# A change to a kernel

A Trainium2 kernel in Tile for eight cores. Each change is traced through the code before it is run; then its result is given, and at the end why.

## The inputs

From the reference program:

~~~python
D_MODEL = 1024
BATCH = 1
SEQ = 256
DEPTH = 1
CHUNK = 64
N_META = 16
EPS = 1e-6
DN_HEADS = 8
DN_HEAD_DIM = 128
DN_QK = DN_HEADS * DN_HEAD_DIM
DN_V = DN_HEADS * DN_HEAD_DIM
CONV_WIDTH = 4
GLA_HEADS = 4
GLA_KEY_DIM = 128
GLA_VAL_DIM = 256
GLA_QK = GLA_HEADS * GLA_KEY_DIM
GLA_V = GLA_HEADS * GLA_VAL_DIM
GLA_RANK = 16
GLA_TAU = 16.0
N_GROUPS = 8
EXPERTS_PER_GROUP = 8
N_EXPERTS = N_GROUPS * EXPERTS_PER_GROUP
TOP_K = 2
D_EXPERT = 512
MOE_BLOCK = 256
IN_SPLITS = (DN_QK, DN_QK, DN_V, DN_V, DN_HEADS, DN_HEADS,
             GLA_QK, GLA_QK, GLA_V, GLA_V, GLA_RANK, D_MODEL, D_MODEL)
D_IN = sum(IN_SPLITS)
kernel_name = 'streaming_hybrid_deltanet_gla_hmoe'
_drawn_inputs = setup_float32
def setup_float32(seed: int = 0) -> dict:
    key = jax.random.key(0)
    ks = jax.random.split(key, 24)
    def nrm(k, shape, scale):
        return jax.random.normal(k, shape, jnp.float32) * scale
    def gain(k, shape):
        return 1.0 + 0.05 * jax.random.normal(k, shape, jnp.float32)
    dt = jnp.exp(jax.random.uniform(ks[5], (DEPTH, DN_HEADS), jnp.float32,
                                    minval=float(np.log(1e-3)), maxval=float(np.log(1e-1))))
    return {
        'x': nrm(ks[0], (BATCH, SEQ, D_MODEL), 1.0),
        'meta_tokens': nrm(ks[1], (N_META, D_MODEL), 1.0),
        'norm_mix': gain(ks[2], (DEPTH, D_MODEL)),
        'w_in': nrm(ks[3], (DEPTH, D_MODEL, D_IN), D_MODEL ** -0.5),
        'conv_dn': nrm(ks[4], (DEPTH, CONV_WIDTH, DN_QK * 2 + DN_V), CONV_WIDTH ** -0.5),
        'a_log': jnp.log(jax.random.uniform(ks[6], (DEPTH, DN_HEADS), jnp.float32, minval=1.0, maxval=16.0)),
        'dt_bias': dt + jnp.log(-jnp.expm1(-dt)),
        'norm_head_dn': gain(ks[7], (DEPTH, DN_HEAD_DIM)),
        'w_proj_dn': nrm(ks[8], (DEPTH, DN_V, D_MODEL), DN_V ** -0.5),
        'w_alpha': nrm(ks[9], (DEPTH, GLA_RANK, GLA_QK), GLA_RANK ** -0.5),
        'b_alpha': nrm(ks[10], (DEPTH, GLA_QK), 0.1),
        'norm_head_gla': gain(ks[11], (DEPTH, GLA_VAL_DIM)),
        'w_proj_gla': nrm(ks[12], (DEPTH, GLA_V, D_MODEL), GLA_V ** -0.5),
        'w_out': nrm(ks[13], (DEPTH, D_MODEL, D_MODEL), D_MODEL ** -0.5),
        'norm_ffn': gain(ks[14], (DEPTH, D_MODEL)),
        'w_group': nrm(ks[15], (DEPTH, D_MODEL, N_GROUPS), D_MODEL ** -0.5),
        'b_group': nrm(ks[16], (DEPTH, N_GROUPS), 0.01),
        'w_router': nrm(ks[17], (DEPTH, D_MODEL, N_EXPERTS), D_MODEL ** -0.5),
        'b_router': nrm(ks[18], (DEPTH, N_EXPERTS), 0.01),
        'w1': nrm(ks[19], (DEPTH, N_EXPERTS, D_MODEL, D_EXPERT), D_MODEL ** -0.5),
        'w3': nrm(ks[20], (DEPTH, N_EXPERTS, D_MODEL, D_EXPERT), D_MODEL ** -0.5),
        'w2': nrm(ks[21], (DEPTH, N_EXPERTS, D_EXPERT, D_MODEL), D_EXPERT ** -0.5),
        'norm_final': gain(ks[22], (D_MODEL,)),
    }
def setup_float32(seed=0):
    import zlib
    import numpy as np
    out = dict(_drawn_inputs(seed))
    spreads = {}
    factors = {'b_group': 5.026, 'b_router': 13.187, 'norm_head_gla': 2.69}
    for name, (base, spread) in spreads.items():
        noise = np.random.default_rng([zlib.crc32(name.encode()), seed]).standard_normal(out[name].shape)
        drawn = base * np.exp(spread * noise) if base else spread * noise
        out[name] = __import__('jax').numpy.asarray(drawn.astype(out[name].dtype))
    for name, factor in factors.items():
        out[name] = (out[name] * factor).astype(out[name].dtype)
    return out
def setup_inputs():
    return {k: jnp.asarray(v).astype(jnp.bfloat16) for k, v in setup_float32(0).items()}
~~~

## The kernel

This version passes the check below. Parts that the changes do not touch are left out, as marked.

~~~python
import numpy as np
from concourse import bass, mybir
from concourse.libnrt import PhysicalAddress, get_dma_mask_from_physical, logical_to_physical_core_id
F32 = mybir.dt.float32
BF = mybir.dt.bfloat16
HF = mybir.dt.float16
U32 = mybir.dt.uint32
I32 = mybir.dt.int32
AF = mybir.ActivationFunctionType
OP = mybir.AluOpType
AX = mybir.AxisListType
ALLC = ("core_a", "core_b", "hbm")
D = 1024
EPS = 1e-6
CAP = 64
GROUPS = [list(range(8))]
DUMP = None
def input_shard_spec():
    return {
        "a_log": (None, ALLC),
        "dt_bias": (None, ALLC),
        "w_alpha": (None, None, ("core_a", "core_b")),
# ... lines 23 to 33 left out
ARENA_BYTES = 194 * 1024
class Arena:
    def __init__(self, pool, size):
        self.pool, self.holes, self.held = pool, [(0, size)], {}
    def tile(self, shape, dt, name, top=False):
        n = mybir.dt.size(dt)
        for d in shape[1:]:
            n *= d
        n = -(-n // 32) * 32
        holes = list(enumerate(self.holes))
        for i, (o, sz) in holes[::-1] if top else holes:
            if sz >= n:
                if top:
                    self.holes[i:i + 1] = [(o, sz - n)] if sz > n else []
                    o = o + sz - n
                else:
                    self.holes[i:i + 1] = [(o + n, sz - n)] if sz > n else []
                t = self.pool.tile(shape, dt, name=name, offset=o)
                assert name not in self.held, name
# ... lines 53 to 55 left out
    def free(self, *names):
        for nm in names:
            self.holes.append(self.held.pop(nm))
        self.holes.sort()
        merged = []
        for o, n in self.holes:
            if merged and merged[-1][0] + merged[-1][1] == o:
                merged[-1] = (merged[-1][0], merged[-1][1] + n)
            else:
                merged.append((o, n))
        self.holes = merged
    def room(self, n):
        return any(sz >= n for _, sz in self.holes)
def _consts():
    i = np.arange(128)
    J, I = i[:, None], i[None, :]
    x = J ^ I
    lev = np.where(J < I, np.floor(np.log2(np.maximum(x, 1))), -1)
    return {
        "id": J == I,
        "ui": J <= I,
        "gm": (J <= I) & (J // 64 == I // 64),
        "levT": lev.T,
    }
def kernel(tc, ins, outs):
# ... lines 81 to 83 left out
    V, S, G, T = nc.vector, nc.scalar, nc.gpsimd, nc.tensor
    out = outs[0]
    sq = nc.sync
    L = 272
    OFF = [0, 16, 144]
    NN = [16, 128, 128]
    es = contextlib.ExitStack()
    with es:
        cp = es.enter_context(tc.tile_pool(name="const", bufs=1))
        ps = es.enter_context(tc.tile_pool(name="ps", bufs=7, space=bass.MemoryType.PSUM))
        psy = es.enter_context(tc.tile_pool(name="psy", bufs=1, space=bass.MemoryType.PSUM))
        mp = Arena(es.enter_context(tc.tile_pool(name="arena", bufs=1)), ARENA_BYTES)
        def bank(dt=F32):
            return ps.tile([128, 512 if dt == F32 else 1024], dt, tag="b", name="bk")
        def nosync(inst, *after):
            for a in after:
                tc.add_manual_dep(inst.ins, a.ins.name, mybir.DependencyInfo(mybir.DependencyClass.NoSync, mybir.DependencyReason.DATA), reason="issue order")
            return inst
        x_t = mp.tile([128, 2, D], BF, name="x_t")
        x_m = mp.tile([16, D], BF, name="x_m")
        xin = ins["x"]
        for t in range(2):
            sq.dma_start(out=x_t[:, t, :], in_=xin[0, t * 128:(t + 1) * 128, :])
        S.dma_start(out=x_m[:], in_=ins["meta_tokens"][:, :])
        rwa = cp.tile([8, 128], BF, name="rwa")
        rwc = cp.tile([12, 128], BF, name="rwc")
        S.dma_start(out=rwa[0:8, :], in_=ins["norm_mix"][0, :].rearrange("(k p) -> k p", p=128))
# ... lines 111 to 113 left out
        cb = cp.tile([128, len(cnames), 128], BF, name="cb")
        G.dma_start(out=cb[:].rearrange("p a b -> p (a b)"), in_=ctab[:, :])
        Cb = {n: cb[:, k, :] for k, n in enumerate(cnames)}
        pid = nc.sync.partition_id()
        gpid = nc.gpsimd.partition_id()
        vpid = nc.vector.partition_id()
        W = {}
        flight = []
        def paced(dma, nq=2, ahead=4):
            end = flight[-1][1] if flight else 0
            done = [d for d, e_ in flight if e_ <= end - ahead]
            if done:
                tc.add_manual_dep(dma.ins, done[-1].ins.name, mybir.DependencyInfo(mybir.DependencyClass.Sync, mybir.DependencyReason.DATA), reason="pacing")
            flight.append((dma, end + nq))
        def late(inst):
            return tc.keep_in_program_order(inst)
        def wload(name, off, n):
            w = mp.tile([128, 8, n], BF, name="w_" + name)
            paced(sq.dma_start(out=w[:], in_=ins["w_in"][0, :, bass.ds(off, n)].rearrange("(k p) c -> p k c", p=128)))
            W[name] = w
        hg = pid // 2
        wload("k", 1024 + pid * 128, 128)
        wload("q", pid * 128, 128)
        wload("v", 2048 + pid * 128, 128)
        wload("gq", 4112 + hg * 128, 128)
        wload("gk", 4624 + hg * 128, 128)
        wload("gv", 5136 + hg * 256, 256)
        wload("z", 3072 + pid * 128, 128)
        wload("r", 6160 + pid * 128, 128)
        wload("gd", 7200 + pid * 128, 128)
        wload("gg", 8224 + pid * 128, 128)
        w_p = mp.tile([128, 8, 256], BF, name="w_p")
        for lo_, nm in ((0, "w_proj_dn"), (64, "w_proj_gla")):
            paced(sq.dma_start(out=w_p[lo_:lo_ + 64], in_=ins[nm][0].rearrange("(h q r) c -> q h (r c)", h=8, r=2)), 1)
        w_o = mp.tile([128, 8, 128], BF, name="w_o")
        paced(sq.dma_start(out=w_o[:], in_=ins["w_out"][0].rearrange("(k p) c -> p k c", p=128)))
        x_s = mp.tile([128, 2, 128], BF, name="x_s")
        V.tensor_copy(x_s[:], x_t[:, :, bass.ds(vpid * 128, 128)])
        w_ab = mp.tile([128, 8, 2], BF, name="w_ab")
        w_16 = mp.tile([128, 8, 16], BF, name="w_16")
        w_al = cp.tile([16, 128], BF, name="w_al")
        rwb = cp.tile([12, 128], BF, name="rwb")
        ald = cp.tile([128, 2], BF, name="ald")
        w_r = cp.tile([128, 72], BF, name="w_r")
        b_r = cp.tile([128, 72], BF, name="b_r")
        g_fin = cp.tile([128, 512], BF, name="g_fin")
        pidc = cp.tile([128, 1], F32, name="pidc")
        ranks = nc.inline_tensor(np.arange(8, dtype=np.float32)[:, None], name="ranks")
        w_lr = mp.tile([128, 8, 16], BF, name="w_lr")
# ... lines 163 to 187 left out
        def stream(limit=96, reserve=0, after=None):
            while todo and limit:
                nm, e, q0 = todo[0]
                if (nm, e) not in we:
                    if not mp.room(8192 + reserve):
                        break
                    we[nm, e] = mp.tile([128, 8, 512] if nm != "w2" else [128, 4, D], BF, name="%s_%d" % (nm, e), top=True)
# ... lines 195 to 197 left out
                while n < most and limit and todo and todo[0][:2] == (nm, e):
                    todo.pop(0)
                    n, limit = n + 1, limit - 1
                m = w.shape[1] // 4
                sl_ = slice(q0 * m, (q0 + n) * m)
                dma = sq.dma_start(out=w[:, sl_], in_=ins[nm][0, e].rearrange("(k p) f -> p k f", p=128)[:, sl_])
                if after is not None:
                    tc.add_manual_dep(dma.ins, after.ins.name, mybir.DependencyInfo(mybir.DependencyClass.Sync, mybir.DependencyReason.DATA), reason="behind the exchange")
# ... lines 206 to 209 left out
        epsc = cp.tile([128, 1], F32, name="epsc")
        V.memset(epsc[:], EPS)
        onesb = cp.tile([128, 128], BF, name="onesb")
        V.memset(onesb[:], 1.0)
        onesf = cp.tile([128, 128], F32, name="onesf")
        V.memset(onesf[:], 1.0)
        idb = Cb["id"]
        idh = cp.tile([128, 128], HF, name="idh")
        V.tensor_copy(idh[:], idb)
        C = {}
        for n in ("id", "ui"):
            C[n] = cp.tile([128, 128], F32, name="f_" + n)
            V.tensor_copy(C[n][:], Cb[n])
            C[n] = C[n][:]
        lm = cp.tile([128, 7, 128], BF, name="lm")
        usb = cp.tile([128, 128], BF, name="usb")
        V.tensor_tensor(usb[:], Cb["ui"], Cb["id"], OP.subtract)
        seg = cp.tile([128, L], F32, name="seg")
# ... lines 228 to 230 left out
        qd2 = mp.tile([128, 2, 2, 128], HF, name="qd2")
        V.memset(qd2[:], 0.0)
        iof = cp.tile([128, 64], F32, name="iof")
        G.iota(iof[:], [[1, 64]], base=0, channel_multiplier=0, allow_small_or_imprecise_dtypes=True)
        slot = cp.tile([128, 8], F32, name="slot")
# ... lines 236 to 238 left out
        def exp_(o, i, **kw):
            return S.activation(o, i, AF.Exp, **kw)
        def ln1p_(o, i):
            return S.activation(o, i, AF.Ln, bias=1.0)
        def sigmoid_(o, i):
            exp_(o, i, scale=-1.0)
            ln1p_(o, o)
            exp_(o, o, scale=-1.0)
        def rsqrt_(o, i, scale, n=128):
            S.activation(o, i, AF.Ln, scale=scale, bias=epsc[:n, :])
            return exp_(o, o, scale=-0.5)
        XT = [x_m[:, :], x_t[:, 0, :], x_t[:, 1, :]]
        junk = cp.tile([128, D], BF, name="junk")
        hT = mp.tile([128, 8, L], HF, name="hT")
        xn = mp.tile([128, 3, D], HF, name="xn")
        st = mp.tile([128, 3, 2], F32, name="st")
        ENG = mybir.EngineType
        ms = tc.manual_schedule(engines={ENG.PE, ENG.Activation, ENG.DVE, ENG.Pool})
        ms.__enter__()
        jkm = mp.tile([16, D], BF, name="jkm")
# ... lines 259 to 265 left out
        cola = cp.tile([128, 20], F32, name="cola")
# ... lines 267 to 269 left out
        for k in range(8):
# ... lines 271 to 274 left out
            if k % 2:
                V.tensor_scalar(hT[:, k, :], tp[:, 0:L], cola[:, k:k + 1], None, OP.mult)
            else:
                S.activation(hT[:, k, :], tp[:, 0:L], AF.Copy, scale=cola[:, k:k + 1])
        for l in range(7):
# ... lines 280 to 284 left out
        def projT(w, m=128, lo=0):
            p = bank()
            for k in range(8):
                T.matmul(p[0:m, 0:L - lo], w[:, k, 0:m], hT[:, k, lo:L], start=(k == 0), stop=(k == 7))
            return p
        def ft(name, n=L, dt=F32):
            return mp.tile([128, n], dt, name=name)
        xc, y, sg, sil, sqq, ri = {}, {}, {}, {}, {}, {}
        for nm in "kqv":
            xc[nm] = ft("xc" + nm, 3 + L)
            V.memset(xc[nm][:, 0:3], 0.0)
            y[nm], sg[nm] = ft("y" + nm), ft("sg" + nm)
            sil[nm] = ft("sil" + nm, L, HF if nm == "v" else F32)
            if nm != "v":
                sqq[nm], ri[nm] = ft("sqq" + nm, L, BF), ft("ri" + nm)
        CS = {"q": 0, "k": 1, "v": 2}
        def evac0(nm, p):
            S.copy(xc[nm][:, 3:], p[:, 0:L])
        def evac1(nm, p):
            S.activation(y[nm][:], p[:, 0:L], AF.Copy, scale=cwf[:, CS[nm], 3:4])
        def conv(nm):
            for j in range(3):
                V.scalar_tensor_tensor(y[nm][:], xc[nm][:, j:j + L], cwf[:, CS[nm], j:j + 1], y[nm][:], OP.mult, OP.add)
        def sig_steps(o, i):
            return [lambda: exp_(o, i, scale=-1.0), lambda: ln1p_(o, o), lambda: exp_(o, o, scale=-1.0)]
        def ssq(nm):
            p = bank()
            T.matmul(p[:, 0:L], onesb[:], sqq[nm][:], start=True, stop=True)
            return p
        ab = mp.tile([128, 3, 2], F32, name="ab")
        V.memset(ab[:], 0.0)
        gcc = mp.tile([128, 3], F32, name="gcc")
        V.memset(gcc[:], 0.0)
        pz, zst = {}, {}
        szr = mp.tile([128, 2, 2, 128], F32, name="szr")
        zr = mp.tile([128, 2, 256], F32, name="zr")
        def zproj(t):
            pz[t] = bank()
            for j, nm in ((0, "z"), (1, "r")):
                for k in range(8):
                    T.matmul(pz[t][:, j * 128:(j + 1) * 128], hT[:, k, OFF[t + 1]:OFF[t + 1] + 128], W[nm][:, k, :], start=(k == 0), stop=(k == 7))
        def zevac(t):
            S.copy(zr[:, t, :], pz[t][:, 0:256])
            th = ft("thz%d" % t, 256)
            zst[t] = sig_steps(th[:], zr[:, t, :]) + [
                lambda: G.tensor_tensor(szr[:, t].rearrange("p a b -> p (a b)"), th[:], zr[:, t, :], OP.mult)]
# ... lines 331 to 356 left out
        aldf = mp.tile([128, 1], F32, name="aldf")
        V.tensor_copy(aldf[:], ald[:, 1:2])
        xa = mp.tile([128, 3], F32, name="xa")
# ... lines 360 to 362 left out
        beta = mp.tile([128, 3], F32, name="beta")
        nea = mp.tile([128, 1], F32, name="nea")
        ax_ = mp.tile([128, 3], F32, name="ax_")
        gg = mp.tile([128, 3], F32, name="gg")
# ... lines 367 to 387 left out
        for t in range(3):
            n = NN[t]
            gb[t] = mp.tile([n, 128], F32, name="gb%d" % t)
# ... lines 391 to 406 left out
        ngc = mp.tile([128, 3], F32, name="ngc")
# ... lines 408 to 412 left out
        for t in (1, 2, 0):
            n = NN[t]
            de = mp.tile([n, n], F32, name="de%d" % t)
# ... lines 416 to 422 left out
        lrT = mp.tile([16, L], HF, name="lrT")
# ... lines 424 to 429 left out
        A = {}
        for t in (1, 2, 0):
            n = NN[t]
            A[t] = mp.tile([n, n], HF, name="A%d" % t)
            V.scalar_tensor_tensor(A[t][0:n, 0:n], pkk[t][0:n, 0:n], beta[0:n, t:t + 1], des[t][0:n, 0:n], OP.mult, OP.mult)
        ams = {}
        def amask(e, t, l0, l1):
            n = NN[t]
            am = mp.tile([n, l1 - l0, n], HF, name="am%d_%d" % (t, l0))
            e.tensor_tensor(am[0:n], A[t][0:n, 0:n].unsqueeze(1).to_broadcast([n, l1 - l0, n]), lm[0:n, l0:l1, 0:n], OP.mult)
            for l in range(l0, l1):
                ams[t, l] = am[0:n, l - l0, :]
        amask(V, 1, 0, 1)
        amask(V, 2, 0, 1)
        amask(V, 0, 0, 4)
        amask(G, 1, 1, 2)
        amask(G, 2, 1, 2)
        for l in range(2, 7):
            amask(G, 1, l, l + 1)
            amask(G, 2, l, l + 1)
        tp = bank(BF)
        T.transpose(tp[:, 0:12], rwb[:], idb[0:12, 0:12])
        colb = cp.tile([128, 12], F32, name="colb")
        V.tensor_copy(colb[:], tp[:, 0:12])
        tp = bank(BF)
        for r in range(2):
            for h in range(2):
                T.transpose(tp[h * 64:(h + 1) * 64, r * 12:(r + 1) * 12], rwb[:, r:128:2], idb[0:12, 0:12])
        colh = cp.tile([128, 2], F32, name="colh")
        for h in range(2):
            V.tensor_copy(colh[h * 64:(h + 1) * 64, :], tp[h * 64:(h + 1) * 64, 0:24].rearrange("p (r c) -> p r c", r=2)[:, :, 8 + h])
        DC = {}
        def level_a(lv):
            st_ = {"lv": lv, "ts": [t for t in (1, 2, 0) if 1 << lv < NN[t]], "nd": {}, "p": {}}
            for t in st_["ts"]:
                n = NN[t]
                st_["nd"][t] = mp.tile([n, 2, n], HF, name="D%d_%d" % (t, lv))
                st_["p"][t] = bank(HF if lv == 0 else F32)
                if lv == 0:
                    T.transpose(st_["p"][t][0:n, 0:n], ams[t, 0], idh[0:n, 0:n])
                else:
                    T.matmul(st_["p"][t][0:n, 0:n], ams[t, lv], DC[t][0:n, 0, :], start=True, stop=True)
            return st_
        def level_b(st_):
            lv = st_["lv"]
            st_["Q"] = {}
            for t in st_["ts"]:
                n = NN[t]
                if lv == 0:
                    V.tensor_tensor(st_["nd"][t][0:n, 1, :], idb[0:n, 0:n], ams[t, 0], OP.subtract)
                else:
                    q = mp.tile([n, n], HF, name="Q%d_%d" % (t, lv))
                    S.copy(q[0:n, 0:n], st_["p"][t][0:n, 0:n])
                    st_["Q"][t] = q
        def level_c(st_):
            lv = st_["lv"]
            for t in st_["ts"]:
                n = NN[t]
                nd = st_["nd"][t]
                if lv == 0:
                    V.tensor_tensor(nd[0:n, 0, :], idb[0:n, 0:n], st_["p"][t][0:n, 0:n], OP.subtract)
                else:
                    dc, q = DC[t], st_["Q"][t]
                    p1 = bank()
                    T.matmul(p1[0:n, 0:n], dc[0:n, 1, :], q[0:n, 0:n], start=True, stop=True)
                    if 2 << lv >= n:
                        V.tensor_tensor(nd[0:n, 0, :], dc[0:n, 0, :], p1[0:n, 0:n], OP.subtract)
                    else:
                        T.matmul(p1[0:n, n:2 * n], q[0:n, 0:n], dc[0:n, 1, :], start=True, stop=True)
                        V.tensor_tensor(nd[0:n], dc[0:n], p1[0:n, 0:2 * n].rearrange("p (a b) -> p a b", a=2), OP.subtract)
            DC.update(st_["nd"])
        class Gather:
            def __init__(self, *dst):
                self.dst = dst
                self.es = contextlib.ExitStack()
                self.cc = self.es.enter_context(tc.collective(replica_groups=GROUPS, shared_outs=[d for d in dst if d is not None], sems=len(dst)))
            def to_first(self, i, src):
                for arm in tc.SwitchCoreId([ENG.Pool], n=128):
                    rank = arm.logical % 8
                    chip = [logical_to_physical_core_id(arm.logical - rank + r, arm.node_id_4) for r in range(8)]
                    first = PhysicalAddress.from_phys(chip[0], node_id=arm.node_id_4)
                    masks = [get_dma_mask_from_physical(c, chip[0]) for c in chip]
                    self.cc.remote_dma(self.dst[i][:, :, :, rank, :], src, remote_sem=self.cc.sems[i], pid=first.pnc,
                                       routing_id=first.rid, dma_engine_mask=masks[rank])
                    if rank == 0:
                        self.cc.wait_inc(self.cc.sems[i], sum(bin(m).count("1") for m in masks), acquire=[self.dst[i]])
            def send(self, *parts):
                incs = []
                for i, s_ in parts:
                    how = {"rearrange": "R p S f -> S p R f"} if i in (4, 6, 8, 10) else {"repeat": "R p a f -> S p a R f" if i == 11 else "R p f -> S p R f"}
                    incs.append(self.cc.remote_dma_broadcast_einops(self.dst[i], s_, remote_sem=self.cc.sems[i], **how))
                for (i, _), inc in zip(parts, incs):
                    self.cc.wait_inc(self.cc.sems[i], inc, acquire=[self.dst[i]])
        lv = level_a(0)
        level_b(lv)
        zproj(0)
        level_c(lv)
        qnT = ft("qnT", L, HF)
        V.scalar_tensor_tensor(qnT[:], sil["q"][:], 128.0 ** -0.5, ri["q"][:], OP.mult, OP.mult)
        conv("v")
        mp.free(*[a + b for a in ("xc", "y", "sg", "sil", "sqq", "ri", "w_") for b in "kq"], "w_v", "x_t", "x_m", "xn", "gb0", "gb1", "gb2", "de0", "de1", "de2")
        G1 = mp.tile([128, 8, 512], HF, name="G1")
        G2 = mp.tile([128, 8, 256], HF, name="G2")
        G3 = mp.tile([128, 8, 202], F32, name="G3")
        GY = mp.tile([128, 4, 8, 64], HF, name="GY")
        S4 = mp.tile([128, 4, 8, 2], BF, name="S4")
        OB = mp.tile([128, 2, 2, 8, 64], BF, name="OB")
        pla = bank()
        T.matmul(pla[:, 0:L], w_al[:], lrT[:], start=True, stop=True)
        la, lab, bb = ft("la"), ft("lab"), ft("bb")
        zevac(0)
        zst[0][0]()
        lv = level_a(1)
        S.activation(lab[:], pla[:, 0:L], AF.Abs, bias=colb[:, 10:11])
        level_b(lv)
        V.tensor_scalar(la[:], pla[:, 0:L], colb[:, 10:11], None, OP.add)
        zproj(1)
        exp_(lab[:], lab[:], scale=-1.0)
        level_c(lv)
        ln1p_(lab[:], lab[:])
        a1, a2, a3 = sig_steps(sg["v"][:], y["v"][:])
        zst[0][1]()
        lv = level_a(2)
        level_b(lv)
        zevac(1)
        zst[1][0]()
        a1()
        V.scalar_tensor_tensor(la[:], la[:], 0.0, lab[:], OP.min, OP.subtract)
        pgm = bank()
        for k in range(8):
            T.matmul(pgm[0:16, 0:256], hT[:, k, 0:16], W["gv"][:, k, :], start=(k == 0), stop=(k == 7))
        level_c(lv)
        V.tensor_tensor_scan(bb[:], seg[:], la[:], 0.0, OP.mult, OP.add)
        a2()
        pgv = {}
        lv = level_a(3)
        level_b(lv)
        zst[0][2]()
        zst[0][3]()
        a3()
        b4 = bb[:, 16:L].rearrange("p (c j) -> p c j", j=64)
        dm = mp.tile([128, 4, 64], F32, name="dm")
        G.tensor_tensor(dm[:], b4, b4[:, :, 31:32].to_broadcast([128, 4, 64]), OP.subtract)
        dl = ft("dl")
        V.tensor_scalar(dl[:, 0:16], bb[:, 0:16], bb[:, 15:16], None, OP.subtract)
        V.tensor_tensor(dl[:, 16:L].rearrange("p (c j) -> p c j", j=64), b4, b4[:, :, 63:64].to_broadcast([128, 4, 64]), OP.subtract)
        pgv[0] = bank()
        for k in range(8):
            T.matmul(pgv[0][:, 0:256], hT[:, k, OFF[1]:OFF[1] + 128], W["gv"][:, k, :], start=(k == 0), stop=(k == 7))
        level_c(lv)
        eq, ek, eb, ekd = ft("eq", 256), ft("ek", 256), ft("eb", 256), ft("ekd")
        gvm = mp.tile([16, 256], HF, name="gvm")
        gv = mp.tile([128, 2, 256], HF, name="gv")
        V.tensor_copy(gvm[:], pgm[0:16, 0:256])
        V.tensor_tensor(sil["v"][:], y["v"][:], sg["v"][:], OP.mult)
        vT = sil["v"]
        zst[1][1]()
        lv = level_a(4)
        exp_(ekd[:], dl[:], scale=-1.0 / 16)
        level_b(lv)
        exp_(eb[:], bb[:, 16:L], scale=1.0 / 16)
        pgv[1] = bank()
        for k in range(8):
            T.matmul(pgv[1][:, 0:256], hT[:, k, OFF[2]:OFF[2] + 128], W["gv"][:, k, :], start=(k == 0), stop=(k == 7))
        level_c(lv)
        kdT = ft("kdT", L, HF)
        V.tensor_tensor(kdT[:], pk[:, 0:L], ekd[:], OP.mult)
        S.copy(gv[:, 0, :], pgv[0][:, 0:256])
        dmf = dm[:].rearrange("p c j -> p (c j)")
        sc = 128.0 ** -0.5
        tpn = {}
        for t in range(3):
            n = NN[t]
            tpn[t] = bank(HF)
            T.transpose(tpn[t][0:n, 0:128], knT[:, OFF[t]:OFF[t] + n], idh[:])
            T.transpose(tpn[t][0:n, 128:256], vT[:, OFF[t]:OFF[t] + n], idh[:])
        Eb = ft("Eb")
        egc = mp.tile([128, 3], F32, name="egc")
        bec = mp.tile([128, 3], F32, name="bec")
        eld = mp.tile([128, 3], F32, name="eld")
        exp_(egc[:], gcc[:])
        V.tensor_tensor(bec[:], egc[:], beta[:], OP.mult)
        for t in range(3):
            n = NN[t]
            exp_(eld[0:n, t:t + 1], gcc[0:n, t:t + 1], scale=-1.0, bias=gcb[0:n, OFF[t] + n - 1:OFF[t] + n])
        kb_tok, kd_tok, vb = {}, {}, {}
        for t in range(3):
            for d, nm in ((kb_tok, "kbt"), (kd_tok, "kdt"), (vb, "vb")):
                d[t] = mp.tile([128, 128], HF, name="%s%d" % (nm, t))
        def dn_ops(t, e):
            n = NN[t]
            if e is S:
                S.activation(kb_tok[t][0:n, :], tpn[t][0:n, 0:128], AF.Copy, scale=bec[0:n, t:t + 1])
                S.activation(kd_tok[t][0:n, :], tpn[t][0:n, 0:128], AF.Copy, scale=eld[0:n, t:t + 1])
                S.activation(vb[t][0:n, :], tpn[t][0:n, 128:256], AF.Copy, scale=beta[0:n, t:t + 1])
            else:
                V.tensor_scalar(kb_tok[t][0:n, :], tpn[t][0:n, 0:128], bec[0:n, t:t + 1], None, OP.mult)
                V.tensor_scalar(kd_tok[t][0:n, :], tpn[t][0:n, 0:128], eld[0:n, t:t + 1], None, OP.mult)
                V.tensor_scalar(vb[t][0:n, :], tpn[t][0:n, 128:256], beta[0:n, t:t + 1], None, OP.mult)
        lv = level_a(5)
        level_b(lv)
        dn_ops(0, S)
        dn_ops(1, S)
        zst[1][2]()
        zst[1][3]()
        tp = bank(HF)
        T.transpose(tp[0:16, 0:128], kdT[:, 0:16], idh[:])
        T.transpose(tp[:, 128:256], kdT[:, 16:144], idh[:])
        T.transpose(tp[:, 256:384], kdT[:, 144:272], idh[:])
        level_c(lv)
        kd_m = mp.tile([16, 128], HF, name="kd_m")
        V.tensor_copy(kd_m[:], tp[0:16, 0:128])
        kd = mp.tile([128, 2, 128], HF, name="kd")
        V.tensor_copy(kd[:].rearrange("p t c -> p (t c)"), tp[:, 128:384])
        pqk = {}
        QKT = {}
        dT = {}
        lv = level_a(6)
        level_b(lv)
        exp_(Eb[:], gcb[:])
        S.copy(gv[:, 1, :], pgv[1][:, 0:256])
        for t in (1, 2):
            pqk[t] = bank()
            T.matmul(pqk[t][:, 0:128], knT[:, OFF[t]:OFF[t] + 128], qnT[:, OFF[t]:OFF[t] + 128], start=True, stop=True)
        level_c(lv)
        Dtb = {t: DC[t][0:NN[t], 0, :] for t in range(3)}
        dn_ops(2, V)
        for t in (1, 2):
            dT[t] = ft("dT%d" % t, 128)
            V.tensor_scalar(dT[t][:], gcb[:, OFF[t]:OFF[t] + 128], gcc[:, t:t + 1], 0.0, OP.subtract, OP.min)
            exp_(dT[t][:], dT[t][:])
            G.tensor_tensor(dT[t][:], dT[t][:], Cb["ui"], OP.mult)
        qdT = ft("qdT", L, HF)
        G.tensor_tensor(qdT[:], qnT[:], Eb[:], OP.mult)
        G.memset(OB[:], 0.0)
        ag = Gather(G1[:], G2[:], G3[:], *[x[:, b] for b in range(4) for x in (S4, GY)], OB[:].rearrange("p t h r c -> p (t h) r c"))
        exp_(eq[:], dmf, scale=1.0 / 16)
        exp_(ek[:], dmf, scale=-1.0 / 16)
        mp.free("la", "lab", "yv", "sgv", "xcv", "dl", "thz0", "thz1", "zr", "w_gv", "w_gq", "w_gk", "w_z", "w_r", "lrT")
        sb, sf = {}, {}
        for c in range(4):
            sf[c], sb[c] = ft("sf%d" % c, 256), ft("sfb%d" % c, 256, BF)
        nwT = {}
        pw = {}
        for t in (1, 2):
            pw[t] = bank()
            T.matmul(pw[t][:, 0:128], kb_tok[t][:], Dtb[t], start=True, stop=True)
        pv0 = bank()
        T.matmul(pv0[0:16, 0:128], Dtb[0], vb[0][0:16, :], start=True, stop=True)
        ps0 = bank()
        T.matmul(ps0[:, 0:256], kd_m[:], gvm[:], start=True, stop=True)
        for t in (1, 2):
            nwT[t] = ft("nwT%d" % t, 128, HF)
            S.activation(nwT[t][:], pw[t][:, 0:128], AF.Copy, scale=-1.0)
        vn = {t: ft("vn%d" % t, 128, HF) for t in range(3)}
        V.tensor_copy(vn[0][0:16, :], pv0[0:16, 0:128])
        pS = bank()
        T.matmul(pS[:, 0:128], kd_tok[0][0:16, :], vn[0][0:16, :], start=True, stop=True)
        for t in (1, 2):
            QKT[t] = ft("QKT%d" % t, 128, HF)
            V.tensor_tensor(QKT[t][:], pqk[t][:, 0:128], dT[t][:], OP.mult)
        Sn0, Snb0, Snb1 = ft("Sn0", 128), ft("Snb0", 128, BF), ft("Snb1", 128, BF)
        V.tensor_copy(Snb0[:], pS[:, 0:128])
        S.copy(Sn0[:], pS[:, 0:128])
        pv1 = bank()
        T.matmul(pv1[:, 0:128], Dtb[1], vb[1][:], start=True, stop=False)
        T.matmul(pv1[:, 0:128], nwT[1][:], Snb0[:], start=False, stop=True)
        V.tensor_copy(sf[0][:], ps0[:, 0:256])
        S.copy(sb[0][:], ps0[:, 0:256])
        V.tensor_copy(vn[1][:], pv1[:, 0:128])
        pS1 = bank()
        T.matmul(pS1[:, 0:128], kd_tok[1][:], vn[1][:], start=True, stop=True)
        po1 = bank()
        T.matmul(po1[:, 0:128], qdT[:, OFF[1]:OFF[1] + 128], Snb0[:], start=True, stop=False)
        T.matmul(po1[:, 0:128], QKT[1][:], vn[1][:], start=False, stop=True)
        qe, ke = ft("qe", 256), ft("ke", 256)
        V.scalar_tensor_tensor(qe[:], pq[:], sc, eq[:], OP.mult, OP.mult)
        e = OFF[1] + 127
        V.scalar_tensor_tensor(Snb1[:], Sn0[:], Eb[:, e:e + 1], pS1[:, 0:128], OP.mult, OP.add)
        pv2 = bank()
        T.matmul(pv2[:, 0:128], Dtb[2], vb[2][:], start=True, stop=False)
        T.matmul(pv2[:, 0:128], nwT[2][:], Snb1[:], start=False, stop=True)
        V.tensor_tensor(ke[:], pk[:, 16:L], ek[:], OP.mult)
        V.tensor_copy(vn[2][:], pv2[:, 0:128])
        po2 = bank()
        T.matmul(po2[:, 0:128], qdT[:, OFF[2]:OFF[2] + 128], Snb1[:], start=True, stop=False)
        T.matmul(po2[:, 0:128], QKT[2][:], vn[2][:], start=False, stop=True)
        dn_o = {}
        def headnorm(nm, p, n, dt_):
            s2 = mp.tile([128, 2], F32, name="s2" + nm)
            S.activation(junk[:, 0:n], p[:, 0:n], AF.Square, accum_out=s2[:, 0:1])
            rsqrt_(s2[:, 1:2], s2[:, 0:1], 1.0 / n)
            return s2
        dn_s = {1: headnorm("d1", po1, 128, None)}
        for c in range(3):
            r0 = (c % 2) * 64
            p = bank()
            T.matmul(p[:, 0:256], kd[r0:r0 + 64, c // 2, :], gv[r0:r0 + 64, c // 2, :], start=True, stop=True)
            V.scalar_tensor_tensor(sf[c + 1][:], sf[c][:], eb[:, c * 64 + 63:c * 64 + 64], p[:, 0:256], OP.mult, OP.add)
            S.copy(sb[c + 1][:], sf[c + 1][:])
            if c == 0:
                do1 = ft("do1", 128)
                V.tensor_copy(do1[:], po1[:, 0:128])
                dn_s[2] = headnorm("d2", po2, 128, None)
                for h in range(2):
                    V.scalar_tensor_tensor(
                        qd2[:, :, h, h * 64:(h + 1) * 64],
                        pq[:].rearrange("p (t h j) -> p t h j", t=2, h=2)[:, :, h, :], sc,
                        eb[:].rearrange("p (t h j) -> p t h j", t=2, h=2)[:, :, h, :], OP.mult, OP.mult)
            if c == 1:
                do2 = ft("do2", 128)
                V.tensor_copy(do2[:], po2[:, 0:128])
# ... lines 742 to 756 left out
        oT = mp.tile([128, 2, 256], HF, name="oT")
# ... lines 758 to 781 left out
        ms.__exit__(None, None, None)
        keep = ("oT", "G1", "G2", "G3", "GY", "S4", "OB", "siggd", "siggg", "w_p", "w_o", "x_s")
        mp.free(*[n for n in mp.held if n not in keep and n[:3] not in ("w1_", "w2_", "w3_")])
        tp = bank(BF)
        xsT = mp.tile([128, 256], F32, name="xsT")
# ... lines 787 to 789 left out
        gw = cp.tile([128, 72], F32, name="gw")
        V.tensor_scalar(gw[:], w_r[:], colb[:, 11:12], None, OP.mult)
        def keep_warm(n, gate=None):
            pw_ = bank()
            prev = None
            if gate is not None:
                prev = T.matmul(pw_[:, 0:8], onesb[:], gate, start=True, stop=True)
            for _ in range(n):
                m = T.matmul(pw_[:], onesb[:], lm[:, 0:4, :], start=True, stop=True)
                if prev is not None:
                    nosync(m, prev)
                prev = m
        ag.send((0, oT[:].rearrange("p a b -> p (a b)")))
        stream(7, after=o_last)
        keep_warm(10)
        pd = bank()
        pg = bank()
        for k in range(8):
            for r in range(2):
                for h, p_ in ((0, pd), (1, pg)):
                    sl_ = slice(h * 64, (h + 1) * 64)
                    T.matmul(p_[:, 0:256], w_p[sl_, k, r * 128:(r + 1) * 128], G1[sl_, k, r * 256:(r + 1) * 256],
                             start=(k == 0 and r == 0), stop=(k == 7 and r == 1))
        m1 = mp.tile([128, 256], F32, name="m1")
        V.tensor_tensor(m1[:], pd[:, 0:256], sig["gd"][:], OP.mult)
        m2 = mp.tile([128, 256], F32, name="m2")
        V.tensor_tensor(m2[:], pg[:, 0:256], sig["gg"][:], OP.mult)
        mg = mp.tile([128, 256], HF, name="mg")
        mg_i = V.tensor_tensor(mg[:], m1[:], m2[:], OP.add)
        mp.free("G1", "oT", "siggd", "siggg", "m1", "m2", "w_p")
        ag.send((1, mg[:]))
        stream(5, after=mg_i)
        pay = mp.tile([128, 202], F32, name="pay")
        payh = pay[:, 0:200].bitcast(HF)
        hsT = mp.tile([128, 256], F32, name="hsT")
# ... lines 825 to 828 left out
        for k in range(8):
            T.matmul(p[:, 0:256], w_o[:, k, :], G2[:, k, :], start=(k == 0), stop=(k == 7))
        V.tensor_tensor(hsT[:], p[:, 0:256], xsT[:], OP.add)
        p = bank()
        for t in range(2):
            for k in range(8):
                T.matmul(p[:, t * 128:(t + 1) * 128], G2[:, k, t * 128:(t + 1) * 128], w_o[:, k, :], start=(k == 0), stop=(k == 7))
        prt = bank()
        for t in range(2):
# ... lines 838 to 841 left out
        pay_i = V.tensor_copy(payh[:, 256:400], prt[:, 0:144])
        mp.free("G2", "w_o", "x_s", "hsT", "xsT")
        keep_warm(6)
        ag.send((2, pay[:]))
        gate = [pay_i]
        stream(reserve=24576, after=gate.pop())
        h2 = G3[:, :, 0:128].bitcast(HF).rearrange("p r (t c) -> p r t c", t=2)
        def st2(name, shape=(), dt=F32):
            return mp.tile([128, 2] + list(shape), dt, name=name)
        def per8(a):
            return a.unsqueeze(2).to_broadcast([128, 2, 8])
        def iof8(n=8):
            return iof[:, 0:n].unsqueeze(1).to_broadcast([128, 2, n])
        plg = bank()
        for r in range(8):
            T.matmul(plg[:, 0:144], idh[:], G3[:, r, 128:200].bitcast(HF), start=(r == 0), stop=(r == 7))
        plg3 = plg[:, 0:144].rearrange("p (t c) -> p t c", t=2)
        keep_warm(3)
        ssr, rs = st2("ssr"), st2("rs")
        V.tensor_reduce(ssr[:], G3[:, :, 200:202].rearrange("p r t -> p t r"), AX.X, OP.add)
        rsqrt_(rs[:], ssr[:], 1.0 / D)
        lo = st2("lo", [72])
# ... lines 864 to 887 left out
        cnt = mp.tile([128, 1], F32, name="cnt")
        cnti = mp.tile([128, 1], I32, name="cnti")
        jk8, gsum, gw_ = mp.tile([128, 8], F32, name="jk8"), st2("gsum"), st2("gw_")
# ... lines 891 to 895 left out
        def gates_0():
            for t in range(2):
                V.scalar_tensor_tensor(lo[:, t, 8:72], plg3[:, t, 8:72], rs[:, t:t + 1], b_r[:, 8:72], OP.mult, OP.add)
        def gates_a():
            V.tensor_tensor(em[:], lo[:, :, 8:72].rearrange("p t (g e) -> p t g e", g=8),
                            oh[:].unsqueeze(3).to_broadcast([128, 2, 8, 8]), OP.mult)
            V.tensor_reduce(ei[:], em[:].rearrange("p t g e -> p t e g"), AX.X, OP.add)
            for t in range(2):
                V.max(mx2[:, t, :], ei[:, t, :])
            V.tensor_tensor(dv[:], mx2[:, :, 1], mx2[:, :, 0], OP.subtract)
            for t in range(2):
                exp_(jk8[:], lo[:, t, 0:8], bias=nm_[:, t:t + 1], accum_out=gsum[:, t:t + 1])
            rexp.append(exp_(dv[:], dv[:]))
# ... lines 909 to 924 left out
        ob = mp.tile([128, 2, 2, 64], BF, name="ob")
        RES = 9216
        flag = []
        ALL5 = (ENG.PE, ENG.Activation, ENG.DVE, ENG.Pool, ENG.SP)
        def moe(b):
            before = set(mp.held)
            X = "_b%d" % b
            def mt(shape, dt, name):
                return mp.tile(shape, dt, name=name + X)
            if b:
                sb_ = mt([128, 2], F32, "slb")
                V.tensor_scalar(sb_[:], sl[:], -float(b * CAP), None, OP.add)
            else:
                sb_ = sl
            selr = mt([128, 2, CAP], HF, "selr")
# ... lines 940 to 961 left out
            Y = psy.tile([128, 512], F32, tag="Y", name="Y")
            if b == 0:
                stream(reserve=RES, after=gate.pop() if gate else None)
            v1 = mt([128, 2], F32, "v1")
            v2 = mt([128, 2], F32, "v2")
# ... lines 967 to 973 left out
            def load(e):
                if b == 0:
                    return
                for nm in ("w1", "w3", "w2"):
                    w = mp.tile([128, 8, 512] if nm != "w2" else [128, 4, D], BF, name="%s_%d%s" % (nm, e, X), top=True)
                    sq.dma_start(out=w[:], in_=ins[nm][0, e].rearrange("(k p) f -> p k f", p=128))
                    we[nm, e] = w
            def up(e, ks, lo_=0, hi=512):
                for k in ks:
                    for a, nm in ((0, "w1"), (1, "w3")):
                        T.matmul(ph[e][a * 64:(a + 1) * 64, lo_:hi], xg[:, k, :], we[nm, e][:, k, lo_:hi], start=(k == 0), stop=(k == 7))
            def act(e, lo_=0, hi=512):
                n = hi - lo_
                si = mt([64, n], F32, "si%d_%d" % (e, lo_))
                S.activation(si[:], ph[e][0:64, lo_:hi], AF.Silu)
                hid[e, lo_] = mt([64, n], BF, "hid%d_%d" % (e, lo_))
                V.scalar_tensor_tensor(hid[e, lo_][:], si[:], gsl[:, e:e + 1], ph[e][64:128, lo_:hi], OP.mult, OP.mult)
            def turn(e, lo_=0, hi=512):
                n = (hi - lo_) // 128
                pt = bank(BF)
                for f in range(n):
                    T.transpose(pt[:, f * 64:(f + 1) * 64], hid[e, lo_][:, f * 128:(f + 1) * 128], idb[0:64, 0:64])
                h_ = mt([128, n, CAP], BF, "hidT%d_%d" % (e, lo_))
                V.tensor_copy(h_[:].rearrange("p f s -> p (f s)"), pt[:, 0:n * 64])
                for f in range(n):
                    hT_[e, lo_ // 128 + f] = h_[:, f, :]
                mp.free("si%d_%d%s" % (e, lo_, X), "hid%d_%d%s" % (e, lo_, X))
            def down(e):
                for f in range(4):
                    for h in range(2):
                        T.matmul(Y[h * 64:(h + 1) * 64, :], hT_[e, f], we["w2", e][:, f, h * 512:(h + 1) * 512],
                                 start=False, stop=(e == 7 and f == 3))
                sfx = "" if b == 0 else X
                mp.free("w1_%d%s" % (e, sfx), "w3_%d%s" % (e, sfx), "w2_%d%s" % (e, sfx))
                mp.free(*[n for n in mp.held if n.startswith("hidT%d_" % e)])
                if b == 0:
                    stream(reserve=RES, after=gate.pop() if gate else None)
            load(0)
            for e in range(8):
# ... lines 1013 to 1016 left out
                if e < 7:
                    load(e + 1)
                ph[e] = bank()
                up(e, range(0, 6))
                if e:
                    turn(e - 1)
                up(e, range(6, 8))
                if e == 0:
                    pg_ = bank()
                    for t in range(2):
                        T.matmul(pg_[0:64, 0:8], sel[:, t, :], gth[:, t, :], start=(t == 0), stop=(t == 1))
                    V.tensor_copy(gsl[:], pg_[0:64, 0:8])
                act(e)
                if e:
                    down(e - 1)
                else:
                    for t in range(2):
                        for h in range(2):
                            T.matmul(Y[h * 64:(h + 1) * 64, :], sel[:, t, :], h2[:, h * 4:(h + 1) * 4, t, :], start=(t == 0), stop=False)
                    V.tensor_scalar(v1[:], sb_[:], 0.0, None, OP.is_ge)
                    V.tensor_scalar(v2[:], sb_[:], float(CAP), None, OP.is_lt)
                    V.tensor_tensor(v1[:], v1[:], v2[:], OP.mult)
                    V.scalar_tensor_tensor(pos[:], gi[:], float(CAP), sb_[:], OP.mult, OP.add)
                    V.scalar_tensor_tensor(pos[:], pos[:], 1.0, v1[:], OP.add, OP.mult)
                    V.tensor_scalar(pos[:], pos[:], -1.0, None, OP.add)
                    for t in range(2):
                        V.tensor_scalar(posb[:, t, :], onesf[:], pos[:, t:t + 1], None, OP.mult)
                if e == 1:
                    pp = bank()
                    for t in range(2):
                        T.matmul(pp[:, t * 128:(t + 1) * 128], posb[:, t, :], idh[:], start=True, stop=True)
                    V.tensor_copy(pT[:], pp[:, 0:256])
                if 2 <= e <= 5:
                    for r in (2 * e - 4, 2 * e - 3):
                        V.tensor_scalar(us[:, r, :], pT[:], slot[:, r:r + 1], None, OP.is_equal)
            late(S.preload_act_table_set("natural_log_exp_and_others"))
            turn(7)
            down(7)
            fo = mt([128, 8, 64], HF, "fo")
            sy = mt([128, 1], F32, "sy")
            syh = mt([128, 2], BF, "syh")
            S.activation(junk[:, 0:512], Y[:], AF.Square, accum_out=sy[:])
            V.tensor_copy(syh[:, 0:1], sy[:])
            V.tensor_tensor(syh[:, 1:2], sy[:], syh[:, 0:1], OP.subtract)
            V.tensor_tensor(fo[:].rearrange("p r c -> p (r c)"), Y[:], g_fin[:], OP.mult)
            ag.send((3 + 2 * b, syh[:]), (4 + 2 * b, fo[:]))
            return us
        def finish(b, us, X):
            def mt(shape, dt, name):
                return mp.tile(shape, dt, name=name + X)
            po = {}
            sst = mt([128, 2], F32, "sst")
            rst = mt([128, 2], F32, "rst")
            pr = bank()
            for t in range(2):
                for r in range(8):
                    T.matmul(pr[:, 2 * t:2 * t + 2], us[:, r, t * 128:(t + 1) * 128], S4[:, b, r, :], start=(r == 0), stop=(r == 7))
            V.tensor_reduce(sst[:], pr[:, 0:4].rearrange("p (t c) -> p t c", t=2), AX.X, OP.add)
            rsqrt_(rst[:], sst[:], 1.0 / D)
            for h in range(2):
                po[h] = bank()
            for t in range(2):
                for r in range(8):
                    for h in range(2):
                        T.matmul(po[h][:, t * 64:(t + 1) * 64], us[h * 64:(h + 1) * 64, r, t * 128:(t + 1) * 128], GY[h * 64:(h + 1) * 64, b, r, :],
                                 start=(r == 0), stop=(r == 7))
            for t in range(2):
                for h in range(2):
                    o, p_ = ob[:, t, h, :], po[h][:, t * 64:(t + 1) * 64]
                    if b:
                        V.scalar_tensor_tensor(o, p_, rst[:, t:t + 1], o, OP.mult, OP.add)
                    elif h:
                        S.activation(o, p_, AF.Copy, scale=rst[:, t:t + 1])
                    else:
                        V.tensor_scalar(o, p_, rst[:, t:t + 1], None, OP.mult)
        def store():
            ag.send((11, ob[:].rearrange("p t h c -> p (t h) c")))
            for t in range(2):
                (S if t else sq).dma_start(out=out[0, t * 128:(t + 1) * 128, :], in_=OB[:, t].rearrange("p h r c -> p (h r c)"))
        def mark():
            return list(mp.holes), dict(mp.held)
        def reset(m):
            mp.holes, mp.held = list(m[0]), dict(m[1])
        us0 = moe(0)
        keep_warm(4)
        ms.__exit__(None, None, None)
        m1 = mark()
        for arm in tc.Switch(dict.fromkeys(ALL5, flag[0]), 2, hint="more"):
            reset(m1)
            with tc.manual_schedule(engines={ENG.PE, ENG.Activation, ENG.DVE}):
                finish(0, us0, "_f%d" % arm)
                m2 = mark()
                for b in range(1, 4) if arm else ():
                    reset(m2)
                    finish(b, moe(b), "_g%d" % b)
                store()
        ag.es.close()
~~~

## The check

Each version is built for the chip and then run in the instruction-level simulator with its race detector on. The run must end, and the outputs must be finite and agree with the reference within bounds. A version can fail by a data race, a semaphore race, a deadlock, NaN or inf, wrong values, a read of memory that it has not written, or a refusal by the build. The simulator fills memory that was never written with NaN and refuses most reads of bytes that still belong to an earlier tile. Tile gives a tile its slot at its first write; tiles of one tag take their slots in the order in which the code first writes them, while other ready work may be reordered; a deadlock over slots is found when the kernel is built.

## Change 1, to the kernel above

~~~diff
--- before.py
+++ after.py
@@ -516,7 +516,7 @@
             def send(self, *parts):
                 incs = []
                 for i, s_ in parts:
-                    how = {"rearrange": "R p S f -> S p R f"} if i in (4, 6, 8, 10) else {"repeat": "R p a f -> S p a R f" if i == 11 else "R p f -> S p R f"}
+                    how = {"rearrange": "R p S f -> S p R f"} if len(s_.shape) == 3 else {"repeat": "R p f -> S p R f"}
                     incs.append(self.cc.remote_dma_broadcast_einops(self.dst[i], s_, remote_sem=self.cc.sems[i], **how))
                 for (i, _), inc in zip(parts, incs):
                     self.cc.wait_inc(self.cc.sems[i], inc, acquire=[self.dst[i]])
@@ -662,7 +662,7 @@
         qdT = ft("qdT", L, HF)
         G.tensor_tensor(qdT[:], qnT[:], Eb[:], OP.mult)
         G.memset(OB[:], 0.0)
-        ag = Gather(G1[:], G2[:], G3[:], *[x[:, b] for b in range(4) for x in (S4, GY)], OB[:].rearrange("p t h r c -> p (t h) r c"))
+        ag = Gather(G1[:], G2[:], G3[:], *[x[:, b] for b in range(4) for x in (S4, GY)], OB[:])
         exp_(eq[:], dmf, scale=1.0 / 16)
         exp_(ek[:], dmf, scale=-1.0 / 16)
         mp.free("la", "lab", "yv", "sgv", "xcv", "dl", "thz0", "thz1", "zr", "w_gv", "w_gq", "w_gk", "w_z", "w_r", "lrT")
@@ -1090,9 +1090,8 @@
                     else:
                         V.tensor_scalar(o, p_, rst[:, t:t + 1], None, OP.mult)
         def store():
-            ag.send((11, ob[:].rearrange("p t h c -> p (t h) c")))
-            for t in range(2):
-                (S if t else sq).dma_start(out=out[0, t * 128:(t + 1) * 128, :], in_=OB[:, t].rearrange("p h r c -> p (h r c)"))
+            ag.to_first(11, ob[:])
+            sq.dma_start(out=out[0].rearrange("(t p) c -> p t c", t=2), in_=OB[:].rearrange("p t h r c -> p t (h r c)"))
         def mark():
             return list(mp.holes), dict(mp.held)
         def reset(m):
@@ -1109,5 +1108,5 @@
                 for b in range(1, 4) if arm else ():
                     reset(m2)
                     finish(b, moe(b), "_g%d" % b)
-                store()
+        store()
         ag.es.close()
~~~

### Trace

1. The diff, in order.
 - `send`: `how` is chosen by `len(s_.shape) == 3` instead of by index; the index 11 form is dropped.
 - `Gather(...)`: the last destination becomes `OB[:]`, shape [128,2,2,8,64], instead of the merged [128,4,8,64]. The destination count is unchanged.
 - `store`: the broadcast of `ob` becomes `ag.to_first(11, ob[:])`. Two output DMAs on two queues become one on `sq`.
 - The call `store()` leaves the `tc.Switch` arms and the inner `manual_schedule`.

2. Does each remaining send keep its form?
 - Index 0 sends `oT` as [128,512], index 1 sends `mg` [128,256], and index 2 sends `pay` [128,202]. All are 2-D, so all repeat as before.
 - `moe(0)` sends (3, `syh` [128,2]) and (4, `fo` [128,8,64]): repeat, then rearrange.
 - `moe(2)` sends 7 and 8; `moe(3)` sends 9 and 10. The odd index is 2-D and the even index 3-D. The old set (4,6,8,10) is exactly the 3-D set, so this closes.

3. Does index 11 still name OB? The list is G1, G2, G3 (0 to 2), then (S4, GY) for b = 0..3 (3 to 10), then OB at 11. `sems=len(dst)` stays 12. Nothing else sends on 11, since `store` was its only user, so no foreign increment can meet that wait.

4. Do the shapes in `to_first` agree? `self.dst[i][:, :, :, rank, :]` on [128,2,2,8,64] gives [128,2,2,64], and `ob` is [128,2,2,64] BF. With the old merged 4-D view this five-index expression would not have fitted, which is why the `Gather` hunk is needed. Rank 0 fills r=0, rank 3 fills r=3 and rank 7 fills r=7. The pieces are disjoint and together cover OB.

5. Who increments and who waits?
 - Every arm issues one `remote_dma` to `chip[0]` with `masks[rank]`. Rank 0 also sends to itself.
 - Only rank 0 waits, for the summed bit count of all eight masks. That is the full total if each masked engine adds one, so no subset of senders can satisfy it.
 - The Trainium skill's DMA page says that each participating engine posts a strongly ordered +1 after its data. It also warns that only the full count means the data has landed. The wait uses the full count; how `remote_dma` counts under a mask is not printed.
 - Ranks 1 to 7 receive nothing on 11 and wait for nothing, so there is no hang there.

6. What do ranks 1 to 7 store? Their OB gets no remote data, yet the `sq.dma_start` reads all of it. `G.memset(OB[:], 0.0)` wrote every byte, so they store zeros, neither NaN nor unwritten bytes. Could that be wrong values? It would be if the check compares every core's output. Which core's `out` is compared is not printed. The helper gathers deliberately to `first`, and the memset, which a full broadcast would not need, fits a result taken from core 0.

7. Could the memset erase arriving data on rank 0? It is traced before `Gather` opens the collective with OB in `shared_outs`. A sender reaches index 11 only after its waits on indices 0 to 4, and those need rank 0's own sends. Rank 0's sends are issued after the collective was entered, so an order exists by the time index 11 is used.

8. Is the store on rank 0 ordered after the arrivals? `wait_inc(..., acquire=[self.dst[i]])` marks OB as acquired in the Pool arm. The `sq` DMA after the switch reads OB, so Tile sees a dependence on it and generates the semaphore. Issue order on a queue is not relied on.

9. Is `ob` ready at the moved call? Both arms run `finish(0, ...)`. Arm 1 then updates `ob` for b = 1, 2, 3. The reads now follow the `Switch`, and `ob` is allocated in `mp` before both `mark()` calls and never freed, so `reset` cannot reuse it. Its writers are S and V; the reader is a DMA, which Tile orders. `store` allocates no arena tile, so the differing arm states do not matter. If ranks took different arms, sends 5 to 10 would already be mismatched; `flag` is set in lines left out.

10. Is the output layout right? `out[0].rearrange("(t p) c -> p t c", t=2)` is [128,2,1024]. OB as `p t (h r c)` is [128,2,1024], with column h*512 + r*64 + c, the same order as the two removed DMAs. Partitions lead, and the last dimension is contiguous. `ag.es.close()` still follows the only use.

11. Weighing. Shapes, indices, counts and initialised bytes all close. The riskiest new access is the `sq` read of OB, closed by the `acquire` on rank 0 and by `G.memset(OB[:], 0.0)` elsewhere. What remains is whether zeros on ranks 1 to 7 are accepted, and the unseen count under a mask. The forecast is a pass.

Verdict before the run: it passes the check (chance of passing: 79 in 100).

### Result

The version was refused by the build.

~~~text
AssertionError: expected contiguous dims after the partition dim: ap=[[2048, 128], [1024, 2], [512, 2], [1, 64]]
~~~

## Trying a fix

The message prints an access pattern of steps 2048, 1024, 512 and 1 over 128, 2, 2 and 64 elements. That is `self.dst[i][:, :, :, rank, :]` of `OB`, shaped [128,2,2,8,64]: `r` steps 64 and lies inside `t` and `h`, so one rank owns four runs of 64 elements, 512 apart, where the remote copy asks for one run per partition. `ag.to_first(11, ob[:])` set it off; `ob[:]` itself is likely dense. To keep one remote copy per core, the repair must give each rank 256 adjacent elements. Placing `r` directly after the partition in `OB` does so with one remote copy per core, so the wait's count stays. Splitting the copy under the same masks would multiply the increments. The output DMA must then undo the order, and no other printed line calls `to_first`.

~~~diff
--- before.py
+++ after.py
@@ -510,5 +510,5 @@
                     first = PhysicalAddress.from_phys(chip[0], node_id=arm.node_id_4)
                     masks = [get_dma_mask_from_physical(c, chip[0]) for c in chip]
-                    self.cc.remote_dma(self.dst[i][:, :, :, rank, :], src, remote_sem=self.cc.sems[i], pid=first.pnc,
+                    self.cc.remote_dma(self.dst[i][:, rank], src, remote_sem=self.cc.sems[i], pid=first.pnc,
                                        routing_id=first.rid, dma_engine_mask=masks[rank])
                     if rank == 0:
@@ -534,5 +534,5 @@
         GY = mp.tile([128, 4, 8, 64], HF, name="GY")
         S4 = mp.tile([128, 4, 8, 2], BF, name="S4")
-        OB = mp.tile([128, 2, 2, 8, 64], BF, name="OB")
+        OB = mp.tile([128, 8, 2, 2, 64], BF, name="OB")
         pla = bank()
         T.matmul(pla[:, 0:L], w_al[:], lrT[:], start=True, stop=True)
@@ -1092,5 +1092,7 @@
         def store():
             ag.to_first(11, ob[:])
-            sq.dma_start(out=out[0].rearrange("(t p) c -> p t c", t=2), in_=OB[:].rearrange("p t h r c -> p t (h r c)"))
+            for t in range(2):
+                for h in range(2):
+                    sq.dma_start(out=out[0, t * 128:(t + 1) * 128, h * 512:(h + 1) * 512].rearrange("p (r c) -> p r c", r=8), in_=OB[:, :, t, h, :])
         def mark():
             return list(mp.holes), dict(mp.held)
~~~

`OB[:, rank]` has steps 256, 128... reduced to 128, 64 and 1 over 2, 2 and 64, which is one run of 256 elements, the shape and order of `ob`. The four stores cover both row halves and both column halves, with column h*512 + r*64 + c. `OB` keeps its size and its memset. What may still show is a fault that the refusal hid: the count under the masks, the arms of `SwitchCoreId`, or zeros stored by ranks 1 to 7. A pass is likelier than not. Chance of passing: 77 in 100.

The patched version passed the check.

The pass confirms that one run of 256 elements per rank is accepted. With the announced count and the four stores as written, the outputs agree with the reference and no race was reported. The patched version was not run on a chip. The patch cures the fault for the check. It gives up the single output DMA for four on `sq`. In the forecast, "steps 256, 128... reduced to" is wrong: `OB[:, rank]` keeps partition step 2048, then 128, 64 and 1; 256 is the dropped step of r.

## Why change 1 failed

The rule that decides the case comes from the build's message alone: the dims after the partition dim must be contiguous. The message names no call, but its steps and counts are exactly those of `self.dst[i][:, :, :, rank, :]`, the destination that `to_first` gives to `remote_dma`, and the build accepted the call once that operand was one run per partition.

`to_first` already stood in the kernel that passed, but nothing printed there calls it. Index 11 went through `send`, whose broadcast took the form `R p a f -> S p a R f`, and the refused expression was never built by a printed line until `store` called `ag.to_first(11, ob[:])`.

On a chip. The build refuses this version, so no program exists and nothing reaches a chip.

The trace in hindsight. Step 4 went wrong. It compared `self.dst[i][:, :, :, rank, :]` with `ob` by shape only, found the ranks' pieces disjoint and closed. It assumed that equal shapes make a legal `remote_dma` operand and never wrote out the steps beside the counts. Step 11 carried this on: it called the `sq` read of `OB` the riskiest new access, while the destination of the first `remote_dma` that a printed line builds was the one refused.

No step asked whether `to_first` had ever been called. The printed kernel reaches index 11 only through `send`, so a pass of that kernel said nothing about this helper.

Step 5 treats `wait_inc` as a wait made by rank 0. By default it only announces the count, and later accesses to the acquired `OB` wait for it; that does not alter the result. Its claim that ranks 1 to 7 wait for nothing is also inexact: where arms announce different totals on one slot, an access after the join waits for the largest, and the join pads the other arms up to it, so there is still no hang. The patched version still clears `OB`, still sends to core 0 alone and still stores on every core, so the zeros that step 6 has ranks 1 to 7 store were no fault under this check.

To carry over. When a change first calls a helper that issues `remote_dma`, write each operand as step and count pairs, not only as a shape: fixing a middle index while a free dim of more than one element before it stays open leaves gaps, which the build refused here after the partition dim. Placing the fixed dim directly after the partition keeps one send and its count, and the local store then has to undo the order; if the repair splits the send instead into pieces that each use the same mask, multiply the announced count too.
